# A change to a kernel

A Trainium2 kernel in Tile. Each change is traced through the code before it is run; then its result is given, and at the end why.

## The inputs

From the reference program:

~~~python
D_MODEL = 1024
BATCH = 1
SEQ = 512
DEPTH = 1
CONV_CH = D_MODEL // 2
CONV_WIDTH = 31
MLA_HEADS = 8
QK_NOPE = D_MODEL // 16
QK_ROPE = D_MODEL // 32
V_DIM = D_MODEL // 16
Q_LORA = 3 * D_MODEL // 8
KV_LORA = D_MODEL // 4
N_BRANCH = 2
IN_COLS = 2 * CONV_CH + Q_LORA + KV_LORA + QK_ROPE + N_BRANCH * D_MODEL
MEM_LEN = 256
X_HEADS = 4
X_HEAD_DIM = D_MODEL // 8
D_FF = 4 * D_MODEL
Q_BLOCK = 128
ROPE_THETA = 10000.0
EPS = 1e-6
CHUNK = 128
A_WIDTH = D_MODEL
A_GROUPS = 8
A_GROUP_DIM = A_WIDTH // A_GROUPS
N_HEADS = 16
HEAD_DIM = 64
B_WIDTH = N_HEADS * HEAD_DIM
DILATED_PATTERNS = ((128, 1), (512, 4), (2048, 16))
BLOCK = 128
N_BRANCHES = 2
NEG_INF = -1e30
IN_COLS_2 = 3 * A_WIDTH + 4 * B_WIDTH + N_BRANCHES * D_MODEL
_drawn_inputs = setup_inputs
def setup_inputs(seed=0):
    out = dict(first_inputs(seed))
    for name, value in second_inputs(seed + 1).items():
        if name != "x":
            out[name + "_2"] = value
    return out
def setup_inputs(seed=0):
    import zlib
    import numpy as np
    out = dict(_drawn_inputs(seed))
    spreads = {}
    factors = {'norm_mix_g': 6.6,
     'conv_b': 3.83,
     'conv_ln_g': 6.507,
     'conv_ln_b': 7.825,
     'q_norm_g': 8.0,
     'kv_norm_g': 8.0,
     'norm_xattn_g': 8.0,
     'norm_mem_g': 8.0,
     'norm_mlp_g': 8.065,
     'final_norm_g': 2.682,
     'b_s_2': 8.232,
     'g_v_2': 25.124}
    for name, (base, spread) in spreads.items():
        noise = np.random.default_rng([zlib.crc32(name.encode()), seed]).standard_normal(out[name].shape)
        drawn = base * np.exp(spread * noise) if base else spread * noise
        out[name] = __import__('jax').numpy.asarray(drawn.astype(out[name].dtype))
    for name, factor in factors.items():
        out[name] = (out[name] * factor).astype(out[name].dtype)
    return out
~~~

## The kernel

This version passes the check below. Parts that the changes do not touch are left out, as marked.

~~~python
import math
from contextlib import ExitStack
import numpy as np
import concourse.bass as bass
import concourse.tile as tile
from concourse import mybir
F32 = mybir.dt.float32
F32R = mybir.dt.float32r
I32 = mybir.dt.int32
AF = mybir.ActivationFunctionType
ALU = mybir.AluOpType
PSUM = bass.MemoryType.PSUM
P = 128
T = 512
NB = T // P
D = 1024
KT = D // P
MEM = 256
EPS = 1e-6
CAUSAL = [P, 2 * P, 3 * P, 4 * P]
NEG = -1.0e30
CONV_W = 31
LATE_GATES = 5
CO = [(0, 0, 0), (0, 0, 0), (0, 0, 2), (2, 2, 2)]
NP = 1
GB = [(n,) for n in range(8)]
XORD = "q0 s0 q1 s1 q2 s2 v o0 q3 s3 o1 o2 o3"
KN = (2, 4, 6, 7)
GT = [(1, 1, 0), (3, 0, 0), (0, 0, 0), (0, 0, 0)]
IN_ORDER = [(t[0], int(t[1])) for t in "l0 l1 g0 v0 g1 v1 g2 v2 g3 v3 l2 l3 l4".split()]
XN, QN = 0, 8
RN = 2
NW, WN = 4, 256
W0S, W1P = 2, 4
GELU_C = math.sqrt(2.0 / math.pi)
_COLS = {}
_ncol = 0
for _name, _n in (
    ("norm_mix_g", 8), ("conv_w", 4 * CONV_W), ("conv_b", 4), ("conv_ln_g", 4), ("conv_ln_b", 4),
    ("q_norm_g", 3), ("kv_norm_g", 2), ("norm_xattn_g", 8), ("norm_mem_g", 8), ("norm_mlp_g", 8),
    ("final_norm_g", 8), ("g_norm_2", 8), ("g_v_2", 8),
):
    _COLS[_name] = _ncol
    _ncol += _n
NCOLS = _ncol
C_IDENT, C_SEL, C_INVF, C_PHASE, C_BIAS, NCONST = 0, 128, 256, 257, 258, 258 + T
def f(ap):
    return ap.bitcast(F32)
class Kernel:
    def __init__(self, tc, io):
        self.tc, self.nc, self.io = tc, tc.nc, io
        self.heads = self.p_turn = 0
        self.due = []
    def gcol(self, name, i, n=1):
        c = _COLS[name] + i
        return self.gains[:, c:c + n]
    def weights(self, src, pieces=1, early=150):
        w, steps = self.weight_steps(src, pieces, early)
        for step in steps:
            step()
        return w
    def weight_steps(self, src, pieces, early):
        nc = self.nc
        raw = self.wraw.tile([P, 1024], F32, tag="wraw", name="wraw")
        hi = self.wsp.tile([P, 1024], F32R, tag="wh", name="wh")
        lo = self.wsp.tile([P, 1024], F32R, tag="wl", name="wl")
        n = 1024 // pieces
        def step(c):
            s = slice(c, c + n)
            with self.early(early):
                nc.sync.dma_start(out=raw[:, s], in_=src[:, s])
                nc.scalar.copy(hi[:, s], raw[:, s])
                nc.vector.tensor_sub(lo[:, s], raw[:, s], f(hi[:, s]))
        return (hi, lo), [lambda c=c: step(c) for c in range(0, 1024, n)]
    def defer(self, k, fn):
        self.due.append([k, fn])
    def tick(self):
        for d in self.due:
            d[0] -= 1
        while True:
            d = next((d for d in self.due if d[0] <= 0), None)
            if d is None:
                return
            self.due.remove(d)
            d[1]()
    def flush(self):
        while self.due:
            self.tick()
    def early(self, n):
        return self.tc.high_priority(offset=n)
    def late(self, n):
        return self.tc.high_priority(offset=-n)
    def mm3(self, out, st, mv, start, stop):
        mm = self.nc.tensor.matmul
        mm(out, st[0], mv[0], start=start, stop=False)
        mm(out, st[0], mv[1], start=False, stop=False)
        mm(out, st[1], mv[0], start=False, stop=stop)
    def ntile(self, ps, w, base, kts, x, stride=P, m=P, first=True, last=True):
        for i in range(kts):
            s = slice(base + i * stride, base + i * stride + m)
            self.mm3(ps, (w[0][:, s], w[1][:, s]), x[i], first and i == 0, last and i == kts - 1)
            self.tick()
    def ps_mm(self, name="mm"):
        return self.ps.tile([P, T], F32, tag="mm", name=name, bufs=3)
    def ps_s(self, name="s"):
        return self.ps.tile([P, T], F32, tag="s", name=name, bufs=2)
    def ps_t(self, name="pt"):
        return self.ps.tile([P, T], F32, tag="pt", name=name, bufs=2)
    def ps_o(self, name="o"):
        return self.ps.tile([P, T], F32, tag="o", name=name, bufs=1)
    def t1(self, name="t1", w=T):
        return self.tmp.tile([P, T], F32, tag="t1", name=name, bufs=3)[:, :w]
    def t2(self, name="t2", w=T):
        return self.tmp.tile([P, T], F32, tag="sq", name=name, bufs=2)[:, :w]
    def split(self, hi, lo, src):
        self.nc.scalar.copy(hi, src)
        self.nc.vector.tensor_sub(lo, src, f(hi))
    def split_scaled(self, hi, lo, src, g):
        self.nc.scalar.activation(hi, src, AF.Copy, scale=g)
        self.nc.vector.scalar_tensor_tensor(out=lo, in0=src, scalar=g, in1=f(hi), op0=ALU.mult, op1=ALU.subtract)
    def pairs(self, hi, lo, kts, w=T):
        return [(hi[:, k, :w], lo[:, k, :w]) for k in range(kts)]
    def col_sums(self, accs, w=T, bank=None):
        st = (bank or self.ps_s)("st")
        for b in range(w // P):
            for i, acc in enumerate(accs):
                self.nc.tensor.matmul(st[:, b:b + 1], acc[:, b * P:(b + 1) * P], self.ones[:, 0:1],
                                      start=i == 0, stop=i == len(accs) - 1)
        return st[:, :w // P]
    def rsqrt(self, st, n, name):
        k = st.shape[-1]
        v = self.tiny.tile([P, 4], F32, tag="v", name="v")
        self.nc.vector.tensor_scalar(v[:, :k], st, 1.0 / n, EPS, op0=ALU.mult, op1=ALU.add)
        r = self.tiny.tile([P, 4], F32, tag="r_" + name, name="r_" + name)
        self.nc.gpsimd.tensor_tensor(out=r[:, :k], in0=v[:, :k], in1=self.mhalf[:, :k], op=ALU.pow)
        return r[:, :k]
    def spread(self, r, bank=None):
        k = r.shape[-1]
        bc = (bank or self.ps_s)("bc")
        for b in range(k):
            self.nc.tensor.matmul(bc[:, b * P:(b + 1) * P], r[:, b:b + 1].to_broadcast([P, P]), self.ident, start=True, stop=True)
        return bc[:, :k * P]
    def square(self, src, scale=1.0, w=T):
        sq = self.t2("sq", w)
        self.nc.scalar.activation(sq, src, AF.Square, scale=scale)
        return sq
    def sum_sq(self, srcs, acc, w=T):
        self.nc.scalar.activation(acc, srcs[0], AF.Square)
        for src in srcs[1:-1]:
            self.nc.vector.tensor_add(acc, acc, self.square(src, w=w))
        self.nc.vector.tensor_add(acc, acc, self.square(srcs[-1], w=w))
        return [acc]
    def add_sq(self, acc, src, n, last, scale=1.0):
        if n == 0:
            self.nc.scalar.activation(acc, src, AF.Square, scale=scale)
        else:
            sq = self.square(src, scale)
            (self.nc.vector if n == last else self.nc.gpsimd).tensor_add(acc, acc, sq)
        return [acc]
    def sp_set(self, ap, widths):
        ends = np.cumsum([0] + widths)
        return [ap[:, a:b] for a, b in zip(ends, ends[1:])]
    def head_scores(self, parts, bias, causal, nk=T):
        nc = self.nc
        nm = self.tiny.tile([P, NB], F32, tag="nm", name="nm", bufs=4)
        ls = self.tiny.tile([P, NB], F32, tag="ls", name="ls", bufs=4)
        out = []
        buf = self.sp_bufs[self.heads % len(self.sp_bufs)]
        self.heads += 1
        for i in range(NB):
            n = (i + 1) * P if causal else nk
            q = slice(i * P, (i + 1) * P)
            s = self.ps_s()
            for c, (qp, kp) in enumerate(parts):
                nc.tensor.matmul(s[:, :n], qp[:, q], kp[:, :n], start=c == 0, stop=c == len(parts) - 1)
            sp = buf[i]
            b = bias[:, T - n:] if causal else bias[:, :n]
            nc.vector.tensor_tensor_reduce(out=sp, in0=s[:, :n], in1=b, scale=-1.0, scalar=3.0e38,
                                           op0=ALU.add, op1=ALU.min, accum_out=nm[:, i:i + 1])
            nc.scalar.activation(sp, sp, AF.Exp, bias=nm[:, i:i + 1], scale=-1.0, accum_out=ls[:, i:i + 1])
            out.append(sp)
            self.tick()
        rl = self.tiny.tile([P, NB], F32, tag="rl", name="rl", bufs=4)
        nc.vector.reciprocal(rl, ls)
        for i in range(NB):
            if i == 3:
                nc.scalar.activation(out[i], out[i], AF.Copy, scale=rl[:, i:i + 1])
            else:
                nc.vector.tensor_scalar_mul(out[i], out[i], rl[:, i:i + 1])
        return out
    def head_out(self, o, ps, v, causal, first=True, last=True):
        nc = self.nc
        nj = ps[-1].shape[-1] // P
        for j in range(nj):
            i0 = j if causal else 0
            w = T - i0 * P
            pt = self.ps_t()
            for i in range(i0, NB):
                nc.tensor.transpose(pt[:, (i - i0) * P:(i - i0 + 1) * P], ps[i][:, j * P:(j + 1) * P], self.ident)
            ph, pl = self.p_bufs[self.p_turn % len(self.p_bufs)]
            self.p_turn += 1
            vs = v(j)
            if len(vs) == 1 and vs[0].dtype == F32:
                nc.scalar.copy(ph[:, :w], pt[:, :w])
                nc.tensor.matmul(o[:, i0 * P:], vs[0], ph[:, :w], start=first and j == 0, stop=last and j == nj - 1)
                self.tick()
                continue
            self.split(ph[:, :w], pl[:, :w], pt[:, :w])
            for c, (vp, pp) in enumerate([(vp, ph) for vp in vs] + [(vs[0], pl)]):
                nc.tensor.matmul(o[:, i0 * P:], vp, pp[:, :w], start=first and j == 0 and c == 0,
                                 stop=last and j == nj - 1 and c == len(vs))
            self.tick()
    def build(self):
        nc, tc, io = self.nc, self.tc, self.io
        with ExitStack() as es:
            pool = lambda name, bufs=1, **kw: es.enter_context(tc.tile_pool(name=name, bufs=bufs, **kw))
            self.cp = pool("const")
            self.wraw = pool("wraw", 2)
            self.wsp = pool("wsp", 2)
            self.tmp = pool("tmp", 4)
            self.tiny = pool("tiny", 2)
            self.rp = pool("rp")
            self.ps = pool("ps", 1, space=PSUM)
            self.gains = self.cp.tile([P, NCOLS], F32, name="gains")
            nc.sync.dma_start(out=self.gains, in_=io["gains"])
            self.cst = self.cp.tile([P, NCONST], F32, name="cst")
            self.ident = self.cst[:, C_IDENT:C_IDENT + P]
            self.ones = self.cp.tile([P, 1], F32, name="ones")
            nc.vector.memset(self.ones, 1.0)
            self.mhalf = self.cp.tile([P, 4], F32, name="mhalf")
            nc.gpsimd.memset(self.mhalf, -0.5)
            self.hp = pool("h")
            with ExitStack() as e1:
                self.block1_front(e1)
                self.xattn_part(e1)
            with ExitStack() as e3:
                b2 = e3.enter_context(tc.tile_pool(name="b2", bufs=1))
                self.h4H = b2.tile([P, KT, T], F32R, name="h4H")
                self.h4L = b2.tile([P, KT, T], F32R, name="h4L")
                self.g12 = self.cp.tile([P, KT], F32, name="g12")
                cf, c2 = _COLS["final_norm_g"], _COLS["g_norm_2"]
                nc.vector.tensor_mul(self.g12, self.gains[:, cf:cf + KT], self.gains[:, c2:c2 + KT])
                with ExitStack() as e2:
                    self.mlp_part(e2)
                self.block2(e3)
    def block1_front(self, es_outer):
        nc, tc, io = self.nc, self.tc, self.io
        self.h = self.hp.tile([P, KT, T], F32, name="h")
        mg = es_outer.enter_context(tc.tile_pool(name="mg", bufs=1))
        self.mgH = mg.tile([P, KT, T], F32R, name="mgH")
        low = lambda name, dtype=F32R: mg.tile([P, KT, T], dtype, tag="low", name=name)
        self.low = low
        with ExitStack() as es:
            pool = lambda name, bufs=1, **kw: es.enter_context(tc.tile_pool(name=name, bufs=bufs, **kw))
            th = pool("thp").tile([P, 16, T], F32, name="th")
            f1 = pool("f1")
            cqH = f1.tile([P, 5, T], F32R, name="cqH")
            cqL = f1.tile([P, 5, T], F32R, name="cqL")
            keys = [[f1.tile([P, T], F32R, name=f"k{part}{a}") for part in "hl"] for a in range(2)]
            tabs = f1.tile([P, 3, T], F32, name="tabs")
            zc = f1.tile([P, 4, T], F32, tag="z", name="zc")
            self.f1 = f1
            warm = self.tiny.tile([P, 1], F32, tag="warm", name="warm")
            nc.scalar.copy(warm, self.ones)
            zero = self.tmp.tile([P, T], F32, tag="sq", name="zero", bufs=2)
            nc.vector.memset(zero, 0.0)
            for _ in range(NW):
                nc.tensor.matmul(self.ps_s("warm")[:, :WN], zero[:, :P], zero[:, :WN], start=True, stop=True)
            xH, xL, x = self.mgH, low("xL"), self.h
            w1, load1 = self.weight_steps(io["w_in"][1], W1P, 0)
            w0 = [lambda k, n=n: keys[k // 4][n][:, k % 4 * P:(k % 4 + 1) * P] for n in range(2)]
            raw0 = th[:, 14:16, :].rearrange("p k t -> p (k t)")
            w_next = None
            for k in range(KT):
                if k % W0S == 0:
                    s = slice(k * P, (k + W0S) * P)
                    nc.sync.dma_start(out=raw0[:, s], in_=io["w_in"][0][:, s])
                    hi, lo = [t[:, k % 4 * P:(k % 4 + W0S) * P] for t in keys[k // 4]]
                    self.split(hi, lo, raw0[:, s])
                nc.sync.dma_start(out=x[:, k, :], in_=io["xT"][:, k, :])
                self.split_scaled(xH[:, k, :], xL[:, k, :], x[:, k, :], self.gcol("norm_mix_g", k))
                if k * W1P % KT == 0:
                    load1[k * W1P // KT]()
            xs = self.pairs(xH, xL, KT)
            r = self.rp.tile([P, T], F32, tag="r", name="r")
            rh = self.rp.tile([P, T], F32, tag="rh", name="rh")
            with ExitStack() as ec:
                c1 = ec.enter_context(tc.tile_pool(name="c1", bufs=1))
                zp = f1.tile([P, 4, T + CONV_W - 1], F32, name="zp")
                nc.gpsimd.memset(zp[:, :, 0:CONV_W - 1], 0.0)
                def norm_latent(sqs, width, name):
                    st = self.tiny.tile([P, 4], F32, name="st" + name, bufs=1)
                    nc.vector.tensor_mul(st, self.col_sums(sqs), self.r_tok)
                    nc.vector.tensor_mul(st, st, self.r_tok)
                    rl = self.rsqrt(st, width, name)
                    nc.vector.tensor_mul(rl, rl, self.r_tok)
                    return rl
                taps = []
                def tap(i, j):
                    src = zp[:, i, j:j + T]
                    wj = self.gcol("conv_w", i * CONV_W + j)
                    if j == 0:
                        nc.scalar.activation(zc[:, i, :], src, AF.Identity, scale=wj, bias=self.gcol("conv_b", i))
                    else:
                        nc.vector.scalar_tensor_tensor(out=zc[:, i, :], in0=src, scalar=wj, in1=zc[:, i, :],
                                                       op0=ALU.mult, op1=ALU.add)
                def some_taps(n):
                    for _ in range(min(n, len(taps))):
                        tap(*taps.pop(0))
                def conv_gate(i, ps):
                    g = self.t1("g")
                    nc.vector.tensor_mul(g, ps, rh)
                    tgs[i] = c1.tile([P, T], F32, tag="tg", name="tg", bufs=2)
                    nc.scalar.activation(tgs[i], g, AF.Tanh)
                def conv_value(i, ps):
                    a = self.t1("a")
                    nc.vector.tensor_mul(a, ps, rh)
                    nc.vector.scalar_tensor_tensor(out=zp[:, i, CONV_W - 1:], in0=tgs[i], scalar=1.0, in1=a,
                                                   op0=ALU.add, op1=ALU.mult)
                    taps.extend((i, j) for j in range(CONV_W))
                tgs = {}
                cr = c1.tile([P, 2, T], F32, name="cr")
                def x_norm(sqs):
                    with self.early(500):
                        self.r_tok = self.rsqrt(self.col_sums(sqs), D, "f")
                        bc = self.spread(self.r_tok)
                        nc.scalar.mul(rh, bc, 0.5)
                        nc.scalar.copy(r, bc)
                def q_norm(sqs):
                    rl = norm_latent(sqs, 384, "q")
                    def go():
                        bc = self.spread(rl)
                        for a in range(2):
                            nc.vector.tensor_mul(tabs[:, a, :], tabs[:, a, :], bc)
                    self.defer(5, go)
                def kv_norm(sqs):
                    rl = norm_latent(sqs, 256, "kv")
                    def go():
                        bc = self.spread(rl)
                        for i in range(2):
                            c = cr[:, i, :]
                            nc.vector.tensor_mul(c, c, bc)
                            self.split_scaled(cqH[:, 3 + i, :], cqL[:, 3 + i, :], c, self.gcol("kv_norm_g", i))
                    self.defer(5, go)
                def k_rope(ps):
                    t = self.t1("kr")
                    nc.vector.tensor_mul(t, ps, r)
                    nc.vector.tensor_mul(t, t, tabs[:, 2, :])
                    tH = c1.tile([P, T], F32R, name="krtH")
                    tL = c1.tile([P, T], F32R, name="krtL")
                    self.split(tH, tL, t)
                    sel = c1.tile([P, P], F32R, name="selr")
                    nc.scalar.copy(sel, self.cst[:, C_SEL:C_SEL + P])
                    def go():
                        kp = self.ps_t("kp")
                        nc.tensor.matmul(kp, sel, tH, start=True, stop=False)
                        nc.tensor.matmul(kp, sel, tL, start=False, stop=True)
                        for (kh, kl), rows in zip(keys, (slice(64, P), slice(0, 64))):
                            self.split(kh[rows, :], kl[rows, :], kp[rows, :])
                    self.defer(6, go)
                def step(n):
                    nonlocal w_next, acc, sqs
                    if n < 2:
                        ps = ps01[n]
                    elif n < 30 - LATE_GATES:
                        w = w_next
                        if n < 29 - LATE_GATES:
                            w_next = self.weights(io["w_in"][n + 1], early=0 if n < 2 else 150)
                    else:
                        w = self.weights(io["w_in"][n])
                    if n >= 2:
                        ps = self.ps_mm()
                    if n == 0:
                        sqs = self.sum_sq([x[:, k, :] for k in range(KT)][::-1], self.rp.tile([P, T], F32, tag="acc", name="acc"))
                        self.defer(XN, lambda sqs=sqs: x_norm(sqs))
                    if n == RN:
                        nc.sync.dma_start(out=self.cst, in_=io["consts"])
                        self.rope_tables(tabs)
                    if n >= 2:
                        self.ntile(ps, w, 0, KT, xs)
                    kind, c = IN_ORDER[n] if n < 13 else ("", 0)
                    if kind == "g":
                        conv_gate(c, ps)
                    elif kind == "v":
                        conv_value(c, ps)
                    elif kind == "l":
                        name, i, last = ("q_norm_g", c, 2) if c < 3 else ("kv_norm_g", c - 3, 1)
                        if c < 3:
                            nc.scalar.activation(cqH[:, c, :], ps, AF.Copy, scale=self.gcol(name, i))
                        else:
                            nc.scalar.copy(cr[:, i, :], ps)
                        if i == 0:
                            acc = c1.tile([P, T], F32, tag="accl", name="accl", bufs=2)
                        sqs = self.add_sq(acc, ps, i, last)
                        if c < 3:
                            nc.vector.scalar_tensor_tensor(out=cqL[:, c, :], in0=ps, scalar=self.gcol(name, i), in1=f(cqH[:, c, :]),
                                                           op0=ALU.mult, op1=ALU.subtract)
                        if i == last:
                            self.defer(QN if c == 2 else 6, lambda fn=(q_norm if c == 2 else kv_norm), sqs=sqs: fn(sqs))
                    elif n == 13:
                        k_rope(ps)
                    else:
                        y = self.t1("y")
                        nc.vector.tensor_mul(y, ps, rh)
                        nc.scalar.activation(th[:, n - 14, :], y, AF.Tanh)
                    some_taps(5)
                acc = sqs = None
                ps01 = [self.ps_mm(), self.ps_mm()]
                for k in range(KT):
                    self.mm3(ps01[0], [wp(k) for wp in w0], xs[k], k == 0, k == KT - 1)
                    self.mm3(ps01[1], [wp[:, k * P:(k + 1) * P] for wp in w1], xs[k], k == 0, k == KT - 1)
                w_next = self.weights(io["w_in"][2], early=0)
                for n in range(30 - LATE_GATES):
                    step(n)
            self.att = pool("att")
            self.mla(th, cqH, cqL, keys, tabs, zc, [lambda n=n: step(n) for n in range(30 - LATE_GATES, 30)], lambda: some_taps(len(taps)))
    def rope_tables(self, tabs):
        nc, io = self.nc, self.io
        pi = self.tmp.tile([P, T], I32, tag="t1", name="posi", bufs=3)
        nc.sync.dma_start(out=pi, in_=io["pos"].to_broadcast([P, T]))
        pf = self.t1("posf")
        nc.scalar.copy(pf, pi)
        ang = self.t1("ang")
        nc.scalar.activation(ang, pf, AF.Copy, scale=self.cst[:, C_INVF:C_INVF + 1])
        k = self.t1("k")
        magic = 1.5 * 2.0 ** 23
        nc.vector.tensor_scalar(k, ang, 1.0 / (2 * math.pi), self.cst[:, C_PHASE:C_PHASE + 1], op0=ALU.mult, op1=ALU.add)
        nc.vector.tensor_scalar(k, k, magic, magic, op0=ALU.add, op1=ALU.subtract)
        c1 = 6.28125
        c2 = float(np.float32(np.round((2 * math.pi - c1) * 2.0 ** 20) / 2.0 ** 20))
        c3 = float(np.float32(2 * math.pi - c1 - c2))
        for c in (c1, c2, c3):
            nc.vector.scalar_tensor_tensor(out=ang, in0=k, scalar=-c, in1=ang, op0=ALU.mult, op1=ALU.add)
        ph = self.tiny.tile([P, 1], F32, name="ph")
        nc.vector.tensor_scalar_mul(ph, self.cst[:, C_PHASE:C_PHASE + 1], 2 * math.pi)
        nc.vector.tensor_scalar(ang, ang, ph, 3.1415925, op0=ALU.add, op1=ALU.min)
        nc.vector.tensor_scalar_max(ang, ang, -3.1415925)
        nc.scalar.activation(tabs[:, 2, :], ang, AF.Sin)
        warm = self.tiny.tile([P, 1], F32, name="warm")
        nc.scalar.activation(warm, tabs[:, 2, 0:1], AF.Tanh)
        sc = 96.0 ** -0.5
        nc.vector.memset(tabs[0:64, 0, :], sc)
        nc.scalar.mul(tabs[64:128, 0, :], tabs[64:128, 2, :], sc)
        nc.scalar.mul(tabs[0:64, 1, :], tabs[0:64, 2, :], sc)
        nc.vector.memset(tabs[64:128, 1, :], sc)
    def conv_norm(self, zc, yH, yL):
        nc = self.nc
        lnh = self.tiny.tile([P, 8], F32, name="lnh", bufs=1)
        c0 = _COLS["conv_ln_g"]
        nc.vector.tensor_scalar_mul(lnh, self.gains[:, c0:c0 + 8], 0.5)
        zs = [zc[:, i, :] for i in range(4)]
        a = self.t2("zsum")
        nc.vector.tensor_add(a, zs[0], zs[1])
        nc.vector.tensor_add(a, a, zs[2])
        nc.vector.tensor_add(a, a, zs[3])
        def mean():
            m = self.tiny.tile([P, 4], F32, tag="mean", name="mean")
            nc.vector.tensor_scalar_mul(m, self.col_sums([a], bank=self.ps_mm), 1.0 / 512)
            self.defer(4, lambda: center(m))
        def center(m):
            bc = self.spread(m, self.ps_mm)
            acc = self.rp.tile([P, T], F32, tag="acc", name="acc")
            for i, z in enumerate(zs):
                nc.vector.tensor_sub(z, z, bc)
                sqs = self.add_sq(acc, z, i, 3)
            self.defer(9, lambda: var(sqs))
        def var(sqs):
            rs = self.rsqrt(self.col_sums(sqs, bank=self.ps_mm), 512, "ln")
            self.defer(4, lambda: norm(rs))
        def norm(rs):
            bc = self.spread(rs, self.ps_mm)
            for i, z in enumerate(zs):
                nc.vector.tensor_mul(z, z, bc)
                t = self.t2("lt")
                nc.scalar.activation(t, z, AF.Tanh, scale=lnh[:, i:i + 1], bias=lnh[:, 4 + i:5 + i])
                nc.scalar.activation(z, z, AF.Identity, scale=lnh[:, i:i + 1], bias=lnh[:, 4 + i:5 + i])
                nc.vector.scalar_tensor_tensor(out=z, in0=t, scalar=1.0, in1=z, op0=ALU.add, op1=ALU.mult)
        def parts():
            for i, z in enumerate(zs):
                self.split(yH[:, i, :], yL[:, i, :], z)
        self.defer(4, mean)
        return parts
    def v_pads(self):
        pads = []
        for i in range(2):
            t = self.att.tile([P, NB, 3, 64], F32, name=f"vp{i}")
            self.nc.gpsimd.memset(t[:, :, 1, :], 0.0)
            pads.append(t)
        return pads
    def fill_pad(self, pad, v, p):
        src = v[:, :, p * P:(p + 1) * P].rearrange("q b (a x) -> q b a x", a=2)
        self.nc.scalar.copy(pad[:, :, 0:3:2, :], src)
    def pad_of(self, pad, a):
        def get(j):
            return [pad[:, j].rearrange("q a x -> q (a x)")[:, a * 64:a * 64 + P]]
        return get
    def v_parts(self):
        return [self.att.tile([P, NB, 2, 2, 64], F32R, name=f"vp{i}") for i in range(2)]
    def fill_v(self, vp, v, p):
        src = v[:, :, p * P:(p + 1) * P].rearrange("q b (a x) -> q b a x", a=2)
        self.split(vp[:, :, :, 0, :], vp[:, :, :, 1, :], src)
    def v_of(self, vp, a):
        def get(j):
            return [vp[:, j, a, :, :].rearrange("q h x -> q (h x)")]
        return get
    def fold(self, o, a):
        rows, other = (slice(0, 64), slice(64, P))[::1 - 2 * a]
        t = self.att.tile([P, T], F32, tag="fold", name="fold", bufs=2)[rows, :]
        self.nc.scalar.copy(t, o[other, :])
        self.nc.vector.tensor_add(t, o[rows, :], t)
        return t
    def from_heads(self, wname, os, fn):
        ws = [self.weights(self.io[wname][n2]) for n2 in range(2)]
        pss = [self.ps_mm() for n in range(3)]
        for n in range(3):
            self.ntile(pss[n], ws[n // 2], (n % 2) * 512, 3, os[:3], last=False)
        for n in range(3):
            self.ntile(pss[n], ws[n // 2], (n % 2) * 512 + 3 * P, 1, os[3:], first=False)
            fn(n, pss[n])
        for n in range(3, KT):
            w = ws[1] if n == 3 else w
            if n > 3 and n % 2 == 0:
                w = self.weights(self.io[wname][n // 2])
            ps = self.ps_mm()
            self.ntile(ps, w, (n % 2) * 512, 4, os)
            fn(n, ps)
    def mla(self, th, cqH, cqL, keys, tabs, zc, gates, last_taps):
        nc, tc, io = self.nc, self.tc, self.io
        att = self.att
        lat_q = self.pairs(cqH, cqL, 3)
        lat_kv = [(cqH[:, 3 + k, :], cqL[:, 3 + k, :]) for k in range(2)]
        oH = att.tile([P, 4, T], F32R, name="oH")
        oL = att.tile([P, 4, T], F32R, name="oL")
        vraw = self.h[:, 0:4, :]
        yH, yL = self.mgH[:, 0:4, :], self.mgH[:, 4:8, :]
        spare = self.h[:, 4:8, :].rearrange("p k t -> p (k t)")
        def buffers(tiles):
            self.sp_bufs = [self.sp_set(spare[:, :1280], CAUSAL), self.sp_set(spare[:, 1280:], CAUSAL[:3]) + [tiles[0]]]
            self.p_bufs = [(t, None) for t in tiles[1:]]
        buffers([th[:, i, :] for i in (13, 14, 15)])
        w = self.weights(io["w_uv"])
        for b in range(NB):
            ps = self.ps_mm()
            for k in range(2):
                s = slice(b * P, (b + 1) * P)
                m = slice(k * T, (k + 1) * T)
                self.mm3(ps, (lat_kv[k][0][:, s], lat_kv[k][1][:, s]), (w[0][:, m], w[1][:, m]), k == 0, k == 1)
                self.tick()
            nc.scalar.copy(vraw[:, b, :], ps)
        pads = self.v_pads()
        bias = self.cst[:, C_BIAS:C_BIAS + T]
        def project(p):
            w = self.weights(io["w_uqk"][p])
# ... lines 554 to 559 left out
            for a in range(2):
# ... lines 561 to 564 left out
                qh = att.tile([P, T], F32R, tag="qh", name="qh", bufs=2)
                ql = att.tile([P, T], F32R, tag="ql", name="ql", bufs=2)
# ... lines 567 to 569 left out
        def scores(p, a, qs):
            (qh, ql), (kh, kl) = qs[a], keys[a]
            return self.head_scores([(qh, kh), (qh, kl), (ql, kh)], bias, True)
        def conv_out(n, w):
            ps = self.ps_mm()
            self.ntile(ps, w, (n % 2) * 512, 4, self.pairs(yH, yL, 4))
            nc.vector.scalar_tensor_tensor(out=th[:, n, :], in0=th[:, n, :], scalar=1.0, in1=ps, op0=ALU.add, op1=ALU.mult)
        def conv_outs(n):
            nonlocal out_w, n_out
            for _ in range(n):
                if n_out % 2 == 0:
                    out_w = self.weights(io["w_conv_out"][n_out // 2])
                conv_out(n_out, out_w)
                n_out += 1
        out_w, n_out = None, 0
        qs = project(0)
        def more(p, i):
            for _ in range(GT[p][i]):
                gates.pop(0)()
            conv_outs(CO[p][i])
# ... lines 590 to 611 left out
        for k in range(0, KT, 4):
            nc.sync.dma_start(out=self.h[:, k:k + 4, :], in_=io["xT"][:, k:k + 4, :])
        os = self.pairs(oH, oL, 4)
        self.mgL = self.low("mgL")
        def merge(n, ps):
            m = self.t1("m")
            nc.vector.scalar_tensor_tensor(out=m, in0=th[:, 8 + n, :], scalar=1.0, in1=ps, op0=ALU.add, op1=ALU.mult)
            nc.vector.tensor_add(m, m, th[:, n, :])
            self.split(self.mgH[:, n, :], self.mgL[:, n, :], m)
        self.from_heads("w_mla_out", os, merge)
    def xattn_part(self, es_outer):
        nc, tc, io = self.nc, self.tc, self.io
        h = self.h
        with ExitStack() as es:
            x2 = es.enter_context(tc.tile_pool(name="hg2", bufs=1))
            hgH = x2.tile([P, KT, T], F32R, name="hgH")
            hgL = x2.tile([P, KT, T], F32R, name="hgL")
            x2 = es.enter_context(tc.tile_pool(name="att2", bufs=1))
            qH, qL = self.mgH[:, 4:8, :], self.mgL[:, 4:8, :]
            self.p_bufs = [[x2.tile([P, T], F32R, name=f"p{part}{i}") for part in "hl"] for i in range(4)]
            self.sp_bufs = [self.sp_set(x2.tile([P, NB * MEM], F32, name=f"sp{i}"), [MEM] * NB) for i in range(3)]
            x2 = es.enter_context(tc.tile_pool(name="x2", bufs=1))
            me = x2.tile([P, KT, MEM], F32, name="me")
            meH = x2.tile([P, KT, MEM], F32R, name="meH")
            meL = x2.tile([P, KT, MEM], F32R, name="meL")
            rm = x2.tile([P, MEM], F32, name="rm")
            kxH = x2.tile([P, 4, MEM], F32R, name="kxH")
            kxL = x2.tile([P, 4, MEM], F32R, name="kxL")
            vxH = x2.tile([P, 2, T], F32R, name="vxH")
            vxL = x2.tile([P, 2, T], F32R, name="vxL")
            warm = self.tiny.tile([P, 1], F32, tag="warm", name="warm")
            nc.scalar.copy(warm, self.ones)
            zero = self.cst[:, C_BIAS:C_BIAS + MEM]
            nc.sync.dma_start(out=me, in_=io["memT"])
            acc = self.rp.tile([P, T], F32, tag="rh", name="accm")
            for k in range(KT):
                self.split_scaled(meH[:, k, :], meL[:, k, :], me[:, k, :], self.gcol("norm_mem_g", k))
            sqs = self.sum_sq([me[:, k, :] for k in range(KT)], acc[:, :MEM], MEM)
            def mem_norm(sqs=sqs):
                self.rm_tok = self.rsqrt(self.col_sums(sqs, MEM), D, "m")
                self.defer(8, lambda: nc.scalar.copy(rm, self.spread(self.rm_tok)))
            self.defer(12, mem_norm)
            mes = self.pairs(meH, meL, KT, MEM)
            def keys(n):
                w = self.weights(io["w_xk"][n])
                ps = self.ps_mm()[:, :MEM]
                self.ntile(ps, w, 0, KT, mes)
                t = self.t1("kx", MEM)
                nc.vector.tensor_mul(t, ps, rm)
                self.split(kxH[:, n, :], kxL[:, n, :], t)
            def values():
                pss = [self.ps_mm() for _ in range(2)]
                for c in range(4):
                    w = self.weights(io["w_xv"][c])
                    for b in range(2):
                        for kk in range(2):
                            k = 2 * c + kk
                            s, m = slice(b * P, (b + 1) * P), slice(kk * T, (kk + 1) * T)
                            self.mm3(pss[b], (meH[:, k, s], meL[:, k, s]), (w[0][:, m], w[1][:, m]), k == 0, k == KT - 1)
                for b in range(2):
                    self.split_scaled(vxH[:, b, :], vxL[:, b, :], pss[b], self.rm_tok[:, b:b + 1])
            acc = self.rp.tile([P, T], F32, tag="acc", name="acc")
            mgs = self.pairs(self.mgH, self.mgL, KT)
            for n in range(KT):
# ... lines 676 to 680 left out
                self.split_scaled(hgH[:, n, :], hgL[:, n, :], hn, self.gcol("norm_xattn_g", n))
                sqs = self.add_sq(acc, hn, n, KT - 1)
                if n in KN:
                    keys(KN.index(n))
            r = self.rp.tile([P, T], F32, tag="r", name="r")
            nc.scalar.mul(r, self.spread(self.rsqrt(self.col_sums(sqs), D, "x")), 128.0 ** -0.5)
            hgs = self.pairs(hgH, hgL, KT)
            oxH = self.mgH[:, 0:4, :]
            oxL = self.mgL[:, 0:4, :]
            def query(n):
                w = self.weights(io["w_xq"][n])
                ps = self.ps_mm()
                self.ntile(ps, w, 0, KT, hgs)
                t = self.t1("qx")
                nc.vector.tensor_mul(t, ps, r)
                self.split(qH[:, n, :], qL[:, n, :], t)
            def scores(n):
                qh, ql, kh, kl = (x[:, n, :] for x in (qH, qL, kxH, kxL))
                return self.head_scores([(qh, kh), (qh, kl), (ql, kh)], zero, False, MEM)
# ... lines 700 to 713 left out
            acc = self.rp.tile([P, T], F32, tag="acc", name="acc")
            def residual(n, ps):
                nc.vector.tensor_add(h[:, n, :], h[:, n, :], ps)
                self.sqs = self.add_sq(acc, h[:, n, :], n, KT - 1)
            self.from_heads("w_xo", oxs, residual)
    def x_out(self, n, pr, vxH, vxL, oxH, oxL):
        o = self.ps_o()
        s = slice(n * P, (n + 1) * P)
        self.head_out(o, pr, lambda j: (vxH[:, j, s], vxL[:, j, s]), False)
        self.split(oxH[:, n, :], oxL[:, n, :], o)
    def mlp_part(self, es):
        nc, tc, io = self.nc, self.tc, self.io
        h = self.h
        x3 = es.enter_context(tc.tile_pool(name="x3", bufs=1))
        hgH = x3.tile([P, KT, T], F32R, name="h3H")
        hgL = x3.tile([P, KT, T], F32R, name="h3L")
        hidH = x3.tile([P, 16, T], F32R, name="hidH")
        hidL = x3.tile([P, 16, T], F32R, name="hidL")
        for k in range(KT):
            self.split_scaled(hgH[:, k, :], hgL[:, k, :], h[:, k, :], self.gcol("norm_mlp_g", k))
        r2 = self.rp.tile([P, T], F32, tag="r", name="r")
        nc.scalar.activation(r2, self.spread(self.rsqrt(self.col_sums(self.sqs), D, "x")), AF.Square)
        hgs = self.pairs(hgH, hgL, KT)
        hids = self.pairs(hidH, hidL, 16)
        acc1 = self.rp.tile([P, T], F32, tag="acc", name="acc")
        acc2 = self.rp.tile([P, T], F32, tag="rh", name="acc2")
# ... lines 740 to 762 left out
    def block2(self, es):
        nc, tc, io = self.nc, self.tc, self.io
        h = self.h
        pool = lambda name, bufs=1, e=es: e.enter_context(tc.tile_pool(name=name, bufs=bufs))
        yb = pool("yb")
        hgH = yb.tile([P, KT, T], F32R, name="hnH")
        hgL = yb.tile([P, KT, T], F32R, name="hnL")
        r1 = self.rsqrt(self.col_sums(self.sqs1), D, "h")
        st2 = self.tiny.tile([P, 4], F32, name="st2")
# ... lines 772 to 774 left out
        rt = self.tiny.tile([P, 4], F32, name="rt", bufs=1)
        nc.vector.tensor_mul(rt, r1, r2)
        r = self.rp.tile([P, T], F32, tag="r", name="r")
# ... lines 778 to 783 left out
        def token_major(wname, half, banks, hgH=hgH, hgL=hgL):
            pss = banks()
            for c in range(4):
                w = self.weights(io[wname][half, c])
                for b in range(NB):
                    for kk in range(2):
                        k = 2 * c + kk
                        s, m = slice(b * P, (b + 1) * P), slice(kk * T, (kk + 1) * T)
                        self.mm3(pss[b], (hgH[:, k, s], hgL[:, k, s]), (w[0][:, m], w[1][:, m]), k == 0, k == KT - 1)
            return pss
        banks0 = lambda: [self.ps_mm(), self.ps_mm(), self.ps_t(), self.ps_t()]
        banks1 = lambda: [self.ps_mm(), self.ps_s(), self.ps_s(), self.ps_o()]
        with ExitStack() as ea:
            self.att = att = ea.enter_context(tc.tile_pool(name="att3", bufs=1))
            v = att.tile([P, NB, D], F32, name="v")
            self.p_bufs = [[att.tile([P, T], F32R, name=f"p{part}{i}") for part in "hl"] for i in range(3)]
            self.sp_bufs = [self.sp_set(att.tile([P, 1280], F32, name=f"sp{i}"), CAUSAL) for i in range(2)]
            x1 = es.enter_context(tc.tile_pool(name="x1", bufs=1, space=bass.MemoryType.DRAM)).tile([NB, P, D], F32, name="x1")
            for k in range(KT):
                nc.vector.tensor_scalar_mul(h[:, k, :], h[:, k, :], self.gcol("final_norm_g", k))
            def residual(half, b, bank):
                ps = bank("x1p")
                for q in range(4):
                    nc.tensor.transpose(ps[:, q * P:(q + 1) * P], h[:, 4 * half + q, b * P:(b + 1) * P], self.ident)
                t = self.t1("x1t")
                nc.scalar.activation(t, ps, AF.Copy, scale=r1[:, b:b + 1])
                nc.sync.dma_start(out=x1[b, :, half * T:(half + 1) * T], in_=t)
            for half, banks in ((0, banks0), (1, banks1)):
                pss = token_major("w_v", half, banks, self.h4H, self.h4L)
# ... lines 813 to 820 left out
            def project(wname, p):
                w = self.weights(io[wname][p])
                ps = self.ps_mm()
                self.ntile(ps, w, 0, KT, hgs)
                return ps
            def queries(p):
                t = project("w_q", p)
                ql = att.tile([P, T], F32R, tag="ql", name="ql", bufs=2)
                parts = []
                for a, (rows, other) in enumerate((halves, halves[::-1])):
                    qq = att.tile([P, T], F32R, tag=f"qq{a}", name="qq", bufs=2)
                    nc.scalar.mul(qq[rows, :], t[rows, :], 0.125)
                    nc.vector.scalar_tensor_tensor(out=ql[rows, :], in0=t[rows, :], scalar=0.125, in1=f(qq[rows, :]),
                                                   op0=ALU.mult, op1=ALU.subtract)
                    nc.scalar.mul(qq[other, :], t[rows, :], 0.125)
                    parts.append((qq, ql[rows, :]))
                return parts
            def keys(p):
                t = project("w_k", p)
                parts = []
                for a, (rows, other) in enumerate((halves, halves[::-1])):
                    kk = att.tile([P, T], F32R, tag=f"kk{a}", name="kk", bufs=2)
                    nc.scalar.copy(kk[rows, :], t[rows, :])
                    nc.vector.tensor_sub(kk[other, :], t[rows, :], f(kk[rows, :]))
                    parts.append((kk, kk[rows, :]))
                self.fill_v(pads[p % 2], v, p)
                return parts
            def scores(p, a, qk):
                bias = att.tile([P, T], F32, tag="bias", name="bias", bufs=2)
                nc.sync.dma_start(out=bias, in_=io["bias2"][2 * p + a])
                return self.head_scores(list(zip(qk[0][a], qk[1][a])), bias, True)
            def gate(p):
                w = self.weights(io["w_bgate"][p])
                ps = self.ps_mm()
                self.ntile(ps, w, 0, KT, hgs)
                y2 = att.tile([P, T], F32, tag="y2", name="y2", bufs=2)
                t = self.t1("tb")
                nc.scalar.activation(t, ps, AF.Tanh, scale=0.5)
                nc.vector.scalar_tensor_tensor(out=y2, in0=t, scalar=1.0, in1=ps, op0=ALU.add, op1=ALU.mult)
                return y2
            def out(p, a, pr, y2):
                o = self.ps_o()
                self.head_out(o, pr, self.v_of(pads[p % 2], a), True)
                y = y2[halves[a], :]
                nc.vector.scalar_tensor_tensor(out=y, in0=y, scalar=0.5, in1=self.fold(o, a), op0=ALU.mult, op1=ALU.mult)
            def branch_gate(gname, n, t):
                w = self.weights(io[gname][n])
                ps = self.ps_mm()
                self.ntile(ps, w, 0, KT, hgs)
                nc.scalar.activation(t, ps, AF.Tanh, scale=0.5)
# ... lines 871 to 893 left out
    def block2_back(self, es, x1, hgs, yb, token_major, banks0, banks1, branch_gate, av0):
        nc, tc, io = self.nc, self.tc, self.io
        h = self.h
        ybH, ybL = yb
        ga = es.enter_context(tc.tile_pool(name="ga", bufs=1))
        vnH = ga.tile([P, NB, D], F32R, name="vnH")
        vnL = ga.tile([P, NB, D], F32R, name="vnL")
        mb = h
        gel = ga.tile([P, NB, D], F32, name="gel")
        ssv = ga.tile([P, NB, 2], F32, name="ssv")
        ws = ga.tile([P, 8, 2, P], F32R, name="ws")
        bs = ga.tile([P, 8, P], F32, name="bs")
# ... lines 906 to 911 left out
        def gelu(out, y, c):
            u = self.t1("u")
            nc.scalar.activation(u, y, AF.Square)
            nc.vector.tensor_scalar(u, u, c * c * 0.044715, 1.0, op0=ALU.mult, op1=ALU.add)
            nc.vector.tensor_mul(u, u, y)
            nc.scalar.activation(u, u, AF.Tanh, scale=c * GELU_C)
            nc.vector.scalar_tensor_tensor(out=out, in0=u, scalar=1.0, in1=y, op0=ALU.add, op1=ALU.mult)
        def gated(n, gname, wname, srcs, out):
            if gname == "w_gb":
                t = h[:, n, :]
            else:
                t = ga.tile([P, T], F32, tag="t2", name="t2", bufs=2)
                branch_gate(gname, n, t)
            w = self.weights(io[wname][n])
            ps = self.ps_mm()
            self.ntile(ps, w, 0, KT, srcs)
            nc.vector.scalar_tensor_tensor(out=out, in0=t, scalar=1.0, in1=ps, op0=ALU.add, op1=ALU.mult)
# ... lines 929 to 937 left out
        sv = self.tiny.tile([P, NB], F32, name="sv")
# ... lines 939 to 946 left out
        for g in range(8):
            parts = []
            for wname in ("w_au", "w_agate"):
# ... lines 950 to 952 left out
                y2 = ga.tile([P, T], F32, tag="y2" + wname, name="y2", bufs=2)
# ... lines 954 to 985 left out
        for b in range(NB):
            nc.sync.dma_start(out=y[:, b, :], in_=x1[b])
        gf = ga.tile([P, D], F32, name="gf")
        nc.sync.dma_start(out=gf, in_=io["g_final_row"].to_broadcast([P, D]))
        ss = ga.tile([P, NB, 2], F32, name="ss")
        def half_block(half, b, ps):
            yb_ = y[:, b, half * T:(half + 1) * T]
            nc.vector.scalar_tensor_tensor(out=yb_, in0=ps, scalar=0.5, in1=yb_, op0=ALU.mult, op1=ALU.add)
            nc.scalar.activation(self.t2("sq"), yb_, AF.Square, accum_out=ss[:, b, half:half + 1])
            if half == 0:
                nc.vector.tensor_mul(yb_, yb_, gf[:, :T])
        def products(ps, b, cs, ws):
            for c in cs:
                for kk in range(2):
                    k = 2 * c + kk
                    s, m = slice(b * P, (b + 1) * P), slice(kk * T, (kk + 1) * T)
                    self.mm3(ps, (mH[:, k, s], mL[:, k, s]), (ws[c][0][:, m], ws[c][1][:, m]), k == 0, k == KT - 1)
        for half, banks in ((0, banks0), (1, banks1)):
            pss = banks()
            for cs in ((0,), (1,), (2, 3)):
                ws = {c: self.weights(io["w_out2"][half, c]) for c in cs}
                for b in range(NB):
                    products(pss[b], b, cs, ws)
                    if cs[-1] == 3:
                        half_block(half, b, pss[b])
                        if half == 1:
                            sv = self.tiny.tile([P, 1], F32, tag="sv1", name="sv1")
# ... lines 1013 to 1016 left out
                            nc.vector.scalar_tensor_tensor(out=y1, in0=y1, scalar=r, in1=gf[:, T:], op0=ALU.mult, op1=ALU.mult)
                            nc.sync.dma_start(out=io["out"][b, :, :T], in_=y0)
                            nc.sync.dma_start(out=io["out"][b, :, T:], in_=y1)
def _tiles(w, nb=P):
    k, n = w.shape
    return np.ascontiguousarray(w.reshape(k // P, P, n // nb, nb).transpose(2, 1, 0, 3)).reshape(n // nb, P, -1)
def _pairs_of(t):
    n, p, c = t.shape
    return np.ascontiguousarray(t.reshape(n // 2, 2, p, c).transpose(0, 2, 1, 3)).reshape(n // 2, p, 2 * c)
def _moving(w):
    k = w.shape[0]
    return np.ascontiguousarray(w.reshape(k // 256, 2, P, T).transpose(0, 2, 1, 3)).reshape(k // 256, P, 2 * T)
def _feat(v):
    return np.asarray(v).reshape(-1, P).T
def _layout(inp):
# ... lines 1032 to 1093 left out
    c[:, C_BIAS:C_BIAS + T] = np.where(dist >= 0, 0.0, NEG)
    a["consts"] = c
    slopes = (2.0 ** (-8.0 * np.arange(1, 17) / 16)).astype(np.float32)
    count = (dist <= 128).astype(int) + (dist % 4 == 0) + (dist % 16 == 0)
# ... lines 1098 to 1101 left out
def kernel(**inputs):
    import concourse.bacc as bacc
    from concourse.bass_utils import run_bass_kernel_spmd
    arrays = _layout(inputs)
    nc = bacc.Bacc("TRN2", target_bir_lowering=False, num_devices=1)
    io = {k: nc.dram_tensor(k + "_dram", v.shape, mybir.dt.from_np(v.dtype), kind="ExternalInput").ap() for k, v in arrays.items()}
    io["out"] = nc.dram_tensor("out_dram", (NB, P, D), F32, kind="ExternalOutput").ap()
    with tile.TileContext(nc, schedule_with_timeline_sim=True) as tc:
        Kernel(tc, io).build()
    r = run_bass_kernel_spmd(nc, [{k + "_dram": v for k, v in arrays.items()}], core_ids=[0])
    got = r.results[0]["out_dram"]
    return np.asarray(got).reshape(1, T, D)
~~~

## The check

Each version is built for the chip and then run in the instruction-level simulator with its race detector on. The run must end, and the outputs must be finite and agree with the reference within bounds. A version can fail by a data race, a semaphore race, a deadlock, NaN or inf, wrong values, a read of memory that it has not written, or a refusal by the build. The simulator fills memory that was never written with NaN and refuses most reads of bytes that still belong to an earlier tile. Tile gives a tile its slot at its first write; tiles of one tag take their slots in the order in which the code first writes them, while other ready work may be reordered; a deadlock over slots is found when the kernel is built.

## Change 1, to the kernel above

~~~diff
--- before.py
+++ after.py
@@ -29,7 +29,7 @@
 GT = [(1, 1, 0), (3, 0, 0), (0, 0, 0), (0, 0, 0)]
 IN_ORDER = [(t[0], int(t[1])) for t in "l0 l1 g0 v0 g1 v1 g2 v2 g3 v3 l2 l3 l4".split()]
 XN, QN = 0, 8
-RN = 2
+RN = 3
 NW, WN = 4, 256
 W0S, W1P = 2, 4
 GELU_C = math.sqrt(2.0 / math.pi)
~~~

### Trace

1. The diff has one hunk. It alters the constant `RN` from 2 to 3. `RN` appears in the printed code only in `if n == RN:` inside `step`. That block issues `nc.sync.dma_start(out=self.cst, in_=io["consts"])` and then `self.rope_tables(tabs)`. It touches the `const` pool tile `cst` `[P, NCONST]` and its slices (`self.ident`, `C_SEL`, `C_INVF`, `C_PHASE`, `C_BIAS`), the tile `tabs`, the tag `t1` (3 slots) and two tiny tiles. No shape, pool size or PSUM tag width changes.

2. Who writes `cst`? In `build` the tile is created by `self.cst = self.cp.tile([P, NCONST], F32, name="cst")`, and `self.ident = self.cst[:, C_IDENT:C_IDENT + P]` is only a view of columns 0 to 127. The adjacent DMA fills `gains`, and the memsets fill `ones` and `mhalf`. The only printed write of `cst` is the DMA inside `if n == RN:`. With the change it is traced at step 3.

3. Who reads `cst` early? The warm-up matmuls read `zero`, which is written by memset. The loop over k splits weights and x with gains only. The prologue `mm3` calls for `ps01` read `w0`, `w1` and `xs`. `col_sums` reads `self.ones[:, 0:1]`, which is written. `rsqrt` reads `mhalf`, which is written. `spread` issues `matmul(bc[:, b * P:(b + 1) * P], r[:, b:b + 1].to_broadcast([P, P]), self.ident, ...)`, so it reads `cst` as the moving operand.

4. When does the first `spread` run? At n = 0 the code does `self.defer(XN, lambda sqs=sqs: x_norm(sqs))` with `XN` = 0, so the list holds `[0, fn]`. Does a tick fire in steps 0 or 1? `ps = ps01[n]` is used, and `self.ntile` runs only under `if n >= 2`. The kinds are `l0` and `l1`, whose branches contain `activation`, `add_sq` and `scalar_tensor_tensor`, and no tick. `some_taps(5)` finds an empty list. The prologue uses `mm3` directly, and `weights` runs its steps without ticking. No tick occurs before step 2.

5. Step 2 by hand: `w = w_next`, the weights of block 3 are requested, and `ps = self.ps_mm()` is taken. The test `n == RN` is now 2 == 3, which is false, so no `cst` DMA is traced. Then `self.ntile(ps, w, 0, KT, xs)` runs. For i = 0 it issues three matmuls and calls `self.tick()`. The entry goes from 0 to -1, satisfies `d[0] <= 0`, and `x_norm` runs at once.

6. Inside `x_norm`: `self.r_tok = self.rsqrt(self.col_sums(sqs), D, "f")` is sound, since `acc` was written by `sum_sq` in step 0. Next comes `bc = self.spread(self.r_tok)`, with k = 4, so four matmuls read `self.ident`. At this point no instruction has written `cst`. Under the old value the DMA preceded this `ntile` in the same step, so the read had a producer.

7. Could reordering rescue the read? Dependencies follow the order in which the code traces accesses. The matmuls come first and the DMA later, in step 3, so the edge between them is a write after a read, which holds the DMA behind the matmuls. `self.early(500)` raises the priority of the readers and does not create a producer. The identity columns are therefore read before any write, on every schedule.

8. What would the values do? `bc` would take unwritten SBUF bytes, NaN in the simulator, and `nc.scalar.mul(rh, bc, 0.5)` would carry them into `conv_gate` of step 2. NaN is a consequence of the unwritten read, which is met first.

9. Remaining reads under the new value: `rope_tables` reads `C_INVF` and `C_PHASE` after its own DMA. `q_norm` can start only after `l2` at n = 10, so `tabs` is written in time. `k_rope` at n = 13 reads `C_SEL` after step 3. The `t1` tiles of `rope_tables` come after `g` of step 2, and each has finished its uses before its slot is needed again in traced order. These close clean.

10. Weighing: one fault was found, and it is certain. The x-normalisation `spread` in step 2 uses `self.ident` one step before the only load of `cst`. Since Tile gives a slot at the first write, the read has either no assigned bytes or bytes never filled. Either form is a read of memory that was never written, ahead of any NaN in an output. A complaint from the builder about the same read is the lesser possibility. The forecast is failure by a read of unwritten memory.

Verdict before the run: it reads memory that it has not written, or goes out of bounds (chance of passing: 2 in 100).

### Result

The version read memory that it had not written, or went out of bounds.

~~~text
RuntimeError: Attempt to read data for sbuf tensor cst_78 (id: 7) accessed memory that's uninitialized
~~~

## Trying a fix

Step 6 found this: `cst_78` is the tile `cst`, read uninitialized through `self.ident` by `spread` at n = 2. The identity columns need a load before that step's `ntile`; `conv_gate` needs `rh` there, so postponing `x_norm` would not do. The other columns can wait for `RN`.

~~~diff
--- before.py
+++ after.py
@@ -374,6 +374,8 @@
                         sqs = self.sum_sq([x[:, k, :] for k in range(KT)][::-1], self.rp.tile([P, T], F32, tag="acc", name="acc"))
                         self.defer(XN, lambda sqs=sqs: x_norm(sqs))
+                    if n == 2:
+                        nc.sync.dma_start(out=self.cst[:, :C_SEL], in_=io["consts"][:, :C_SEL])
                     if n == RN:
-                        nc.sync.dma_start(out=self.cst, in_=io["consts"])
+                        nc.sync.dma_start(out=self.cst[:, C_SEL:], in_=io["consts"][:, C_SEL:])
                         self.rope_tables(tabs)
                     if n >= 2:
~~~

Columns 0 to 127 now have a writer before the first `spread`, and the rest of `cst` is written at n = 3, before `rope_tables`, `k_rope` or the bias reads it. The two column ranges are disjoint and add no tile. The remaining risk is the shifted order of `t1`: `g` now precedes the four rope tiles, but its uses end without waiting on them, so no slot cycle appears. A pass is expected. Chance of passing: 93 in 100.

The patched version passed the check.

The run confirms that with columns 0 to 127 of `cst` loaded at n = 2 and the other 642 at `RN` = 3 the check passes; the patched version was not run on a chip. The patch cures the fault, since `spread` gains a producer. It gives up part of the postponement: 128 of the 770 columns still load in step 2, through one more DMA. `rope_tables` stays at step 3.

## Why change 1 failed

The deciding rule is that dependencies follow the order in which the code traces accesses: a read traced before the write gets no dependency on it, and the later DMA waits for the readers. Before the change, `RN = 2` put the DMA ahead of that step's `ntile`, hence ahead of the first tick. A chip would be harmed too: the matmuls would multiply by leftover SBUF contents, and unless these happened to be the identity, `r` and `rh` would scale later results wrongly.

The trace in hindsight. Steps 4 to 6 decided it, and they hold when recounted: the entry goes from 0 to -1 after one `mm3` of three matmuls, and `spread` issues four matmuls. The message settles the doubt left in step 10 between a builder complaint and a simulated read: the build finished and the simulator refused the bytes. Step 8's spread of NaN was not reached. The patched version keeps step 9's order, with `g` ahead of the `t1` tiles of `rope_tables`, and passed, so no second fault was hidden there.

To carry over. When a change moves the step at which a constant is loaded, find its first reader in traced order, counting ticks to place the readers in deferred callbacks, and check that the load of the bytes it reads is traced before it.
